# A change to a kernel

A Trainium2 kernel in Tile. Each change is traced through the code before it is run; then its result is given, and at the end why.

## The inputs

From the reference program:

~~~python
D_MODEL = 2048
BATCH = 1
SEQ = 256
DEPTH = 1
DEC_BATCH = 8
DEC_SEQ = 4
PAST_LEN = 2048
PAGE_SIZE = 128
LRU_WIDTH = D_MODEL // 2
LRU_BLOCKS = 8
LRU_BS = LRU_WIDTH // LRU_BLOCKS
LRU_C = 8.0
CONV_W = 4
GLA_HEADS = 4
GLA_DK = D_MODEL // 4 // GLA_HEADS
GLA_DV = D_MODEL // 2 // GLA_HEADS
GLA_RANK = 16
GLA_TAU = 16.0
GLA_CHUNK = 64
MLSTM_HEADS = 4
MLSTM_WIDTH = D_MODEL // 2
MLSTM_DH = MLSTM_WIDTH // MLSTM_HEADS
MLSTM_QKV_BS = 4
MLSTM_NB = MLSTM_WIDTH // MLSTM_QKV_BS
MLSTM_CHUNK = 64
D_FF = 4 * D_MODEL
N_BRANCH = 3
EPS = 1e-6
SPLIT_SIZES = (LRU_WIDTH, GLA_HEADS * GLA_DK, GLA_HEADS * GLA_DK, GLA_HEADS * GLA_DV, GLA_RANK,
               GLA_HEADS * GLA_DV, MLSTM_WIDTH, MLSTM_WIDTH, 2 * MLSTM_HEADS, N_BRANCH * D_MODEL)
D_IN = (LRU_WIDTH + 2 * GLA_HEADS * GLA_DK + 2 * GLA_HEADS * GLA_DV + GLA_RANK
        + 2 * MLSTM_WIDTH + 2 * MLSTM_HEADS + N_BRANCH * D_MODEL)
kernel_name = 'hybrid_rglru_gla_mlstm_decoder_step'
~~~

The reference program's inputs, by name, type and shape:

~~~text
x_prompt: float32 [1, 256, 2048]
x_sample: float32 [8, 4, 2048]
c_prompt: float32 [1, 2048]
c_sample: float32 [8, 2048]
state_lru_h: float32 [1, 8, 1024]
state_lru_conv: float32 [1, 8, 3, 1024]
state_gla: float32 [1, 8, 4, 128, 256]
state_mlstm_C: float32 [1, 8, 4, 256, 256]
state_mlstm_n: float32 [1, 8, 4, 256]
state_mlstm_m: float32 [1, 8, 4]
state_mlstm_conv: float32 [1, 8, 3, 1024]
w_ada: float32 [1, 2048, 12288]
b_ada: float32 [1, 12288]
g_norm1: float32 [1, 2048]
g_norm2: float32 [1, 2048]
w_in: float32 [1, 2048, 12312]
lru_conv_w: float32 [1, 4, 1024]
lru_conv_b: float32 [1, 1024]
lru_w_a: float32 [1, 8, 128, 128]
lru_b_a: float32 [1, 1024]
lru_w_x: float32 [1, 8, 128, 128]
lru_b_x: float32 [1, 1024]
lru_lam: float32 [1, 1024]
gla_w_g2: float32 [1, 16, 512]
gla_b_g: float32 [1, 512]
gla_g_norm: float32 [1, 256]
ml_conv_w: float32 [1, 4, 1024]
ml_conv_b: float32 [1, 1024]
ml_w_q: float32 [1, 256, 4, 4]
ml_w_k: float32 [1, 256, 4, 4]
ml_w_v: float32 [1, 256, 4, 4]
ml_b_if: float32 [1, 8]
ml_g_norm: float32 [1, 256]
w_br_lru: float32 [1, 1024, 2048]
w_br_gla: float32 [1, 1024, 2048]
w_br_ml: float32 [1, 1024, 2048]
w_out: float32 [1, 2048, 2048]
w_ff1: float32 [1, 2048, 8192]
w_ff2: float32 [1, 8192, 2048]
g_final: float32 [2048]
~~~

## The kernel

This version passes the check below. Parts that the changes do not touch are left out, as marked.

~~~python
import math
from contextlib import ExitStack, contextmanager, nullcontext
import concourse.bass as bass
import concourse.tile as tile
from concourse import mybir
from concourse._compat import with_exitstack
F32 = mybir.dt.float32
F32R = mybir.dt.float32r
AF = mybir.ActivationFunctionType
ALU = mybir.AluOpType
AX = mybir.AxisListType
P = 128
D = 2048
KT = D // P
NP = 256
NB = 8
TS = 4
NS = NB * TS
N = NP + NS
# ... lines 20 to 31 left out
def _offsets(spec):
    off, at = {}, 0
# ... lines 34 to 39 left out
B_LRU, B_Q, B_GATE, B_MX, B_MO, B_MG = 0, 2, 6, 8, 10, 12
@with_exitstack
def trunk(ctx, tc, io):
    nc = tc.nc
    PSUM = bass.MemoryType.PSUM
    V, S, G, T, Q = nc.vector, nc.scalar, nc.gpsimd, nc.tensor, nc.sync
    cp = ctx.enter_context(tc.tile_pool(name="cp", bufs=1))
    big = ctx.enter_context(tc.tile_pool(name="big", bufs=1))
    wp = ctx.enter_context(tc.tile_pool(name="wp", bufs=3))
    sp = ctx.enter_context(tc.tile_pool(name="sp", bufs=2))
    pm = ctx.enter_context(tc.tile_pool(name="pm", bufs=4, space=PSUM))
    px = ctx.enter_context(tc.tile_pool(name="px", bufs=2, space=PSUM))
    pi = ctx.enter_context(tc.tile_pool(name="pi", bufs=1, space=PSUM))
    pa = ctx.enter_context(tc.tile_pool(name="pa", bufs=1, space=PSUM))
    ring = ctx.enter_context(tc.tile_pool(name="ring", bufs=1))
# ... lines 55 to 59 left out
    def slot(i, dt=F32):
        shape = [P, 2, 8, N] if dt == F16 else [P, 8, N]
        return big.tile(shape, dt, tag=f"s{i}", name=nm(f"s{i}"))
    def flat(t):
        return t.rearrange("p a n -> p (a n)")
# ... lines 65 to 68 left out
    def sc(shape, tag, bufs=2):
# ... lines 70 to 72 left out
    first = 144
# ... lines 74 to 77 left out
    def Pm(n):
        a, w = POFF[n]
        return par[:, a:a + w]
    ident, eye = C("ident"), C("eye")
    ones = cp.tile([P, P], F32, tag="ones", name="ones")
# ... lines 83 to 95 left out
        def f(h):
            T.matmul(p[:, 0:w], ident[:, 32 * h:32 * h + 1].to_broadcast([P, P]), r[:, 0:w], start=True, stop=True)
        return f
    at = {"raw": (None,), "hi": (None,), "lo": (None,), "n": 0}
    bufs = {"raw": 3, "hi": 3, "lo": 3}
# ... lines 101 to 106 left out
            return sp.tile([P, 1028], dt, tag="st", name=nm("st"), bufs=2)[:, 0:1024]
# ... lines 108 to 110 left out
        return [weight_tile(n) for n in ("raw", "hi", "lo")]
    def stream(w, blk, act, kt, evac, g0=0, width=512, ahead=True, k0=0, kg=2, behind=None, banks=None):
        nm_t = width // P
        pss = banks or [pm.tile([P, 512], F32, tag="mm", name=nm("mm")) for _ in range(nm_t)]
        for g in range(k0 // kg, kt // kg):
            with tc.high_priority() if ahead else nullcontext():
                raw, hi, lo = (t.rearrange("p (k m) -> p k m", k=kg) for t in weight_tiles())
# ... lines 118 to 120 left out
                    pace["lo"] = V.tensor_tensor(out=lo, in0=raw, in1=hi.bitcast(F32), op=ALU.subtract)
            def part(m, kk, i):
                k = kg * g + kk
                ps, ms = pss[m][:, :N], slice(m * P, (m + 1) * P)
# ... lines 125 to 135 left out
            if behind and g == 1:
                for m in range(nm_t):
                    for kk in range(kg):
                        for i in range(2):
                            with tc.issue_after(pace["last"].ins):
                                part(m, kk, i)
            for m in range(nm_t):
                for kk in range(kg):
                    for i in range(2 if behind and g == 1 else 0, 3):
                        part(m, kk, i)
                if g == kt // kg - 1:
                    with tc.high_priority():
                        evac(m, pss[m][:, :N])
            yield
    def power_of_two(p, n, of, keep=None):
        q, t, u = (of[:, i:i + 1] for i in (4, 5, 6))
        V.tensor_reduce(out=q, in_=p[:, 0:n], axis=AX.X, op=ALU.add)
        if keep is not None:
# ... lines 154 to 158 left out
    def rows_total(of, n, p=None):
        p = misc() if p is None else p
        T.matmul(p[:, 0:n], words(ones, 1, BF16), words(of[:, 0:n], 1, BF16), start=True, stop=True)
# ... lines 162 to 164 left out
    def in_order():
        traced = nc.cur_bb.bb.instructions
        n = len(traced)
        yield
        for i in traced[n:]:
            if i.engine in queued:
                tc.add_manual_dep(i, queued[i.engine].name, mybir.DependencyInfo(mybir.DependencyClass.NoSync, mybir.DependencyReason.DATA),
                                  reason="in_order")
            if i.engine in (mybir.EngineType.PE, mybir.EngineType.Activation, mybir.EngineType.DVE):
                queued[i.engine] = i
    taken = {"n": 0, "of": 0}
    def bank():
        taken["n"] += 1
        return longp() if taken["of"] and taken["n"] % taken["of"] == 0 else pm.tile([P, 512], F32, tag="mm", name=nm("mm"))
    class Block:
        def __init__(self, w, blk, width, g0=0, by_act=(0, 2), branch=None):
            self.w, self.blk, self.g0, self.by_act, self.branch = w, blk, g0, by_act, branch
            self.nm_t, self.kg = width // P, 1024 // width
# ... lines 183 to 189 stand in the diff
        def scale(self):
            self.t, self.u = power_of_two(self.p, 4, self.of, None if self.branch is None else self.of[:, 0:1])
            if self.branch in pipe["sums"]:
                self.weigh()
        def weigh(self):
            z = pipe["sums"]["z"]
            V.scalar_tensor_tensor(z, self.of[:, 0:1], pipe["sums"][self.branch], z, ALU.mult, ALU.add)
# ... lines 197 to 203 stand in the diff
        def start(self, act, back, factor):
            if self.branch is not None:
                self.weigh()
            self.c = self.of[:, 7:8]
            V.scalar_tensor_tensor(self.c, self.t, factor, back, ALU.mult, ALU.mult)
            self.act = act
            self.ps = [bank() for _ in range(self.nm_t)]
        def multiply(self, g, hi, lo, ms, kks):
            hi, lo = (t_.rearrange("p (k m) -> p k m", k=self.kg) for t_ in (hi, lo))
            for m in ms:
                for kk in kks:
                    k = self.kg * g + kk
                    xh, xl = self.act(k)
                    for i, (a, x) in enumerate(((hi, xh), (hi, xl), (lo, xh))):
                        pace["last"] = T.matmul(self.ps[m][:, :N], a[:, kk, m * P:(m + 1) * P], x, start=k == 0 and i == 0,
                                                stop=k == 4 * self.kg - 1 and i == 2)
    pipe = {"blocks": [], "places": [], "raws": {}, "pairs": {}, "fetched": 0, "scanned": 0, "converted": 0, "totals": 0, "at": 0,
            "scan": 12, "total": 8, "now": None, "first": None, "before": {}, "after": {}, "sums": {}, "once": (), "when": {}}
    def pipe_fetch():
        while pipe["places"] and pipe["fetched"] < 4 * len(pipe["blocks"]):
            i = pipe["fetched"]
# ... lines 225 to 231 stand in the diff
            i = pipe["scanned"]
            pipe["blocks"][i // 4].scan(i % 4, pipe["raws"][i])
            pipe["scanned"] += 1
    def pipe_total(to):
        while pipe["totals"] < min(to + 1, len(pipe["blocks"])) and pipe["scanned"] >= 4 * pipe["totals"] + 4:
            pipe["blocks"][pipe["totals"]].total()
            pipe["totals"] += 1
    def pipe_convert(to):
        to = min(to, 4 * pipe["totals"] - 1, pipe["converted"] + 1)
        while pipe["converted"] <= to:
            i = pipe["converted"]
            b, g = pipe["blocks"][i // 4], i % 4
            if g == 0:
                b.scale()
            tag = ("uh", "hi", "lo")[i % 3]
            t = (wp if i % 3 else sp).tile([P, 2048], F16, tag=tag, name=nm("pair"), bufs=3)
# ... lines 248 to 261 stand in the diff
                with in_order():
                    with ahead():
                        for f in pipe["before"].pop(s, ()):
                            f()
                        if g == 0:
                            b.start(act, back() if callable(back) else back, factor)
                            pipe["now"] = b if pipe["total"] == 8 else None
                            if pre:
                                pre(b.c)
# ... lines 271 to 284 stand in the diff
                    del pipe["pairs"][s]
                    if pipe["first"]:
                        while pipe["first"] and pipe["when"].get(4 * pipe["totals"] + 3, s) <= s - 2 and 4 * pipe["totals"] - 8 <= s:
                            pipe_total(pipe["totals"])
                    elif not pipe["now"]:
                        pipe_total((s + pipe["total"]) // 4)
                    for f in pipe["after"].pop(s, ()):
# ... lines 292 to 298 stand in the diff
        for _ in gen:
            if pace["every"]:
                if pace["n"] >= 0:
                    step(pace["every"][pace["n"] % len(pace["every"])])
# ... lines 303 to 309 stand in the diff
    side = []
    def beside(g):
        side.append(g)
        return g
    def finish(g):
        while g in side:
            if next(g, side) is side:
                side.remove(g)
    ct, th9 = (t288()[:, 0:KT * 9].rearrange("p (k c) -> p k c", k=KT) for _ in range(2))
    Q.dma_start(ct, io["ct"])
    S.activation(th9, ct, AF.Tanh, scale=0.5)
    V.scalar_tensor_tensor(th9, th9, 1.0, ct, ALU.add, ALU.mult)
    silc = cp.tile([P, KT * 9 + 23], F32, tag="silc", name="silc")
    V.memset(silc[:, KT * 9:], 0.0)
    V.tensor_scalar(silc[:, 0:KT * 9].rearrange("p (k c) -> p k c", k=KT), th9, 0.5, None, ALU.mult)
    def words(a, i, dt):
        return a.bitcast(dt).rearrange("p (a two) -> p a two", two=2)[:, :, i]
    mod = cp.tile([P, 6, KT, 9], F32, tag="mod", name="mod")
    modf = mod.rearrange("p j k c -> p (j k c)")
    bada = Pm("bada").rearrange("p (j k) -> p j k", j=6)
    def by_feature(ps, h, n):
        t = t288()[:, 0:n]
        V.transpose(t, ps[:, 256 * h:256 * h + n])
        return t.rearrange("p (m c) -> p m c", c=32)
    slots = {"ids": (None,), "n": 1, "queue": Q}
    halves_of = []
    def raw_tile():
        i = slots["ids"][slots["n"] % len(slots["ids"])]
        slots["n"] += 1
        if i is None:
            return [ring.tile([P, 2048], F32, tag="ag", name=nm("ag"))]
        if i == "xh":
            halves_of.append(0)
            g = 2 * (len(halves_of) % 2)
            return [flat(big.tile([P, 4, N], F32, tag=f"xh{g + j}", name=nm("xc")))[:, 0:1024] for j in range(2)]
        if i == "st":
            return [sp.tile([P, 1028], F32, tag="st", name=nm("st"), bufs=2)[:, 0:1024] for _ in range(2)]
        if i == "uh":
            return [sp.tile([P, 2048], F16, tag="uh", name=nm("uh"), bufs=3).bitcast(F32) for _ in range(2)]
        return [flat(slot(i))[:, 0:2048]]
    def cond_product(name, load, each, cols, stat, finish, kt=KT):
        acc_ = []
        def products(raw, q):
            if not acc_:
                acc_.append(pa.tile([P, 512], F32, tag="pa", name=nm("pa")))
            ps = acc_[0]
# ... lines 356 to 379 left out
    def ada_finish(kind, n=8):
        def finish(h, pv):
# ... lines 382 to 384 left out
            if kind in (SC1, SC2):
                gg = Pm("g1" if kind == SC1 else "g2")
                V.scalar_tensor_tensor(o, o, 1.0, gg[:, r].unsqueeze(2).to_broadcast([P, n, 9]), ALU.add, ALU.mult)
        return finish
    wada = {k: io["wada"][i] for i, k in enumerate((GT1, SH2, SC2, GT2))}
    def silu_c(k):
        return silc[:, 9 * k:9 * k + 32]
    def ada(kind):
        def load(raw, k):
            if len(raw) == 2:
                for h in range(2):
                    slots["queue"].dma_start(raw[h], wada[kind][h, k])
            else:
                slots["queue"].dma_start(raw[0].rearrange("p (h m) -> p h m", h=2), wada[kind][:, k].rearrange("h p m -> p h m"))
        return cond_product(kind, load, 1, 2048, silu_c, ada_finish(kind))
    def ada_half(name, kind, h):
        def load(raw, q):
            for i, r in enumerate(raw):
                n = 2 // len(raw)
                a = 2 * q + n * i
                slots["queue"].dma_start(r.rearrange("p (k m) -> p k m", k=n), wada[kind][h, a:a + n].rearrange("k p m -> p k m"))
        return cond_product(name, load, 2, 1024, silu_c, lambda _, pv: ada_finish(kind)(h, pv))
    def ada_quarter(kind, h):
        def load(raw, q):
            n = 2048 // len(raw)
            for i, r in enumerate(raw):
                Q.dma_start(r, io["wq"][int(kind == SH1), h, q, :, n * i:n * i + n])
        return cond_product(f"{'sh' if kind == SH1 else 'sc'}{h}", load, 4, 512, silu_c, lambda _, pv: ada_finish(kind, 4)(h, pv))
    def shift_product(name, dst, base, each, step):
        nb = 2 * len(dst)
        def load(raw, q):
            for i in range(each):
                k = each * q + i
                w = io["win"][base:base + nb, k // 2, :, 512 * (k % 2):512 * (k % 2) + 512]
                Q.dma_start(raw[0][:, 512 * nb * i:512 * nb * (i + 1)].rearrange("p (b m) -> p b m", b=nb), w.rearrange("b p m -> p b m"))
        def add(d, o, last):
# ... lines 421 to 427 stand in the diff
        def end(h, pv):
            o = sc([P, 8, 9], "cor")
            V.tensor_copy(o, pv[:, :, 0:9])
            shifts.append(beside(add(dst[h], o, shifts[-1] if shifts else None)))
        return cond_product(name, load, each, 512 * nb, lambda k: modf[:, (SH1 * KT + k) * 9:(SH1 * KT + k) * 9 + 32], end, 4)
    done = set()
    held = []
    shifts = []
    def units():
        yield from ada_quarter(SC1, 0)
        for h in range(1, 4):
            yield from ada_quarter(SC1, h)
            yield from ada_quarter(SH1, h)
        yield from ada_quarter(SH1, 0)
        yield from shift_product("corb", (lx,), B_LRU, 2, 2)
        yield from shift_product("cora", (qk, vv), B_Q, 1, 1)
        yield from ada(GT1)
        for h in range(2):
            yield from ada_half(f"sj{h}", SH2, h)
        for h in range(2):
            yield from ada_half(f"sm{h}", SC2, h)
        for h in range(2):
            yield from ada_half(f"gt{h}", GT2, h)
    left = units()
    also = {}
    def load_one():
        u = next(left, None)
        if u:
            held.append((u[0], u[1](), u[2], u[3]))
    late = []
    def evaluate():
        while late:
            late.pop()()
    def visit(n=99):
        evaluate()
        for _ in range(min(n, len(held))):
            name, raw, products, end = held.pop(0)
            products(raw)
            if end:
                done.add(name)
                if name == "gt0":
                    late.append(end)
                else:
                    end()
    def step(cs):
        for c in cs:
            if c == "L":
                load_one()
            elif c == "E":
                evaluate()
            elif c in "VF":
                with tc.high_priority(), tc.issue_after(pace["last"].ins):
                    visit(4 if c == "F" else 99)
            elif c in also:
# ... lines 482 to 487 left out
            visit(len(names) - names[::-1].index(n) if n in names else 99)
    def sumsq(ps, x, k, s):
        if k == 0:
            S.activation(s, x, AF.Square)
            return
        sq = t288()
# ... lines 494 to 506 stand in the diff
        pace["sq"] = S.activation(sq, x, AF.Square)
        if 0 < k < KT - 4:
            G.tensor_tensor(out=s, in0=s, in1=sq, op=ALU.add)
        else:
            pair.append(sq)
        if k == KT - 1:
            with tc.issue_after(pace["last"].ins):
                for i, q in enumerate(pair):
                    T.matmul(ps[:, :N], ones, q, start=i == 0, stop=i == 4)
# ... lines 516 to 524 left out
    def rstd_of(ps):
        return inv_sqrt(row("lf"), ps[:, :N], bias=eps, scale=1.0 / D)
    def smp(a):
        return a[..., NP:N].rearrange("p k (b t) -> p k b t", b=NB)
    def split(dst_h, dst_l, src):
        n = src.shape[1]
        step = 2 if len(src.shape) == 3 else n
        for a in range(0, n, step):
            r = slice(a, min(a + step, n))
            S.activation(dst_h[:, r], src[:, r], AF.Copy)
# ... lines 535 to 542 left out
    xl = [big.tile([P, n, N], F32R, tag=f"xl{i}", name=nm("xl")) for i, n in enumerate((9, 7))]
# ... lines 544 to 546 left out
    ps = longp()
# ... lines 548 to 553 left out
        def f(m, p):
            S.copy(dst[:, base + m, :], p)
        return f
    slots.update(ids=(3, 4, 5, 6, 7, None, "st", "uh"), n=0)
    for u in range(4):
        load_one()
    for u in range(4):
        for k in range(2 * u, min(2 * u + 2, 4)):
            sq = t288()
# ... lines 563 to 573 left out
    def samples(x, r, kind, op, V=V):
        xs, h = x[:, :, NP:N], pair_in(xh, r.start)[:, :, NP:N]
        V.tensor_tensor(out=smp(x), in0=smp(x), in1=mod[:, kind, r, 1:9].unsqueeze(3).to_broadcast([P, 2, NB, TS]), op=op)
# ... lines 577 to 581 left out
        return V.tensor_tensor(out=low(r.start, 2)[:, :, NP:N], in0=xs, in1=h.bitcast(F32), op=ALU.subtract)
    def scale(k, order=None):
# ... lines 584 to 587 left out
        def now(e):
# ... lines 589 to 609 left out
        V.tensor_tensor(out=x[:, :, NP:N], in0=x[:, :, NP:N], in1=rs[:, NP:N].unsqueeze(1).to_broadcast([P, 2, NS]), op=ALU.mult)
# ... lines 611 to 640 left out
        V.tensor_tensor(out=smp(x), in0=smp(x), in1=sh_u[:, r, 1:9].unsqueeze(3).to_broadcast([P, 2, NB, TS]), op=ALU.add)
        V.tensor_copy(h, xs)
        V.tensor_tensor(out=x16[0][:, r, 1, NP:N], in0=xs, in1=h, op=ALU.subtract)
# ... lines 644 to 670 left out
        def f(m, p):
            d = dst[:, base + m, :]
            V.tensor_tensor(out=d, in0=d, in1=p, op=ALU.add)
# ... lines 674 to 681 left out
    def norm_part():
        for k in range(2 * len(sums) + 4, 2 * len(sums) + 6):
            sq = ssq if k == 4 else t288()
# ... lines 685 to 720 left out
    also.update(X=more_x, N=norm_part)
# ... lines 722 to 725 left out
    def conv_tile(x, y, w, b, m):
        S.activation(y[:, m, 0:NP], x[:, m, 0:NP], AF.Identity, bias=b[:, m:m + 1], scale=w[:, m, 3:4])
# ... lines 728 to 730 left out
    def conv(x, y, w, b, state, cout, scr, tiles=range(8)):
        w = w.rearrange("p (k j) -> p k j", k=8)
        f = flat(scr)
# ... lines 734 to 753 left out
            conv_tile(x, y, w, b, m)
            yield
    def lru():
        while not shifts or shifts[0] in side:
            yield
        def log_sigmoid():
            lam = Pm("lam")
# ... lines 761 to 787 stand in the diff
        for m in range(4):
            conv_tile(lx, uc, Pm("lcw").rearrange("p (k j) -> p k j", k=8), Pm("lcb"), m)
            yield
            next(rest, None)
            yield
        hb, ls2, ls4 = res
# ... lines 794 to 796 left out
        wa = flat(wax)[:, 0:1024].rearrange("p (n d) -> p n d", n=8)
        wx = flat(wax)[:, 1024:2048].rearrange("p (n d) -> p n d", n=8)
        G.dma_start(flat(wax)[:, 0:2048], io["lruw"])
        yield from conv(lx, uc, Pm("lcw"), Pm("lcb"), "lst", "o_lconv", slot(1), range(4, 8))
        thr, thi, tt = slot(5), slot(0), slot(1)
        aa = thr
        ps = {}
        for n in range(8 + 2):
            if n >= 2:
                i = n - 2
                for j, t in ((0, thr), (1, thi)):
                    S.activation(t[:, i, :], ps.pop((i, j))[:, :N], AF.Tanh, bias=hb[:, j, i:i + 1], scale=0.5)
                S.activation(tt[:, i, :], thr[:, i, :], AF.Tanh, bias=ls2[:, i:i + 1], scale=ls2[:, i:i + 1])
                S.activation(aa[:, i, :], thr[:, i, :], AF.Exp, bias=ls4[:, i:i + 1], scale=ls4[:, i:i + 1])
            if n < 8:
                for j, w in ((0, wa), (1, wx)):
                    ps[n, j] = misc()
                    T.matmul(ps[n, j][:, :N], w[:, n, :], uc[:, n, :], start=True, stop=True)
# ... lines 815 to 825 left out
        st = sc([P, 8, NB], "lh0", 1)
        V.tensor_tensor(out=st, in0=aa[:, :, NP:N:TS], in1=Pm("h0").rearrange("p (k b) -> p k b", k=8), op=ALU.mult)
        V.tensor_tensor(out=thi[:, :, NP:N:TS], in0=thi[:, :, NP:N:TS], in1=st, op=ALU.add)
# ... lines 829 to 831 left out
        for h in range(8):
            r = slice(h * N, (h + 1) * N)
            V.tensor_tensor_scan(flat(hh)[:, r], flat(aa)[:, r], flat(thi)[:, r], 0.0, ALU.mult, ALU.add)
# ... lines 835 to 837 left out
        G.tensor_copy(ho[:, :, 0:1], hh[:, :, NP - 1:NP])
        G.tensor_copy(ho[:, :, 1:9], hh[:, :, NP + 3:N:TS])
        G.dma_start(io["o_lh"], ho)
        yield from measured(ylru, hh, slot(0, F16), "lam0", 0)
    ready_ = []
    def branches():
# ... lines 844 to 850 stand in the diff
        y16 = dst
        for h in range(4):
            S.activation(pipe["junk"][:, 0:2 * N], flat(src[:, 2 * h:2 * h + 2]), AF.Square, accum_out=of[:, h:h + 1])
            if h == 1:
                yield
        yield
        p = rows_total(of, 4)
        yield
        t, u = power_of_two(p, 4, of, of[:, 0:1])
        V.tensor_scalar(of[:, 0:1], of[:, 0:1], 16.0, None, ALU.mult)
        if branch == 0:
            z.append(sc([P, 8], "lam3", 1))
            V.memset(z[0], 0.0)
            pipe["sums"]["z"] = z[0][:, 0:1]
        pipe["sums"][branch] = of[:, 0:1]
        for h in range(4):
            r = slice(2 * h, 2 * h + 2)
            S.activation(y16[:, 0, r], src[:, r], AF.Copy, scale=u)
# ... lines 869 to 877 left out
    for w, first_, n in ((io["win2"], 0, 4),):
        pipe["blocks"] += [Block(w, first_ + i, 256) for i in range(n)]
    def branch_blocks(br, w):
        gates_of = [[Block(io["win2"], 2 * (B_MG - B_GATE + 4 * br + b) + i, 256) for i in range(2)] for b in range(4)]
        outs = [Block(io[w], b, 512, branch=br) for b in range(4)]
        if br == 0:
            pipe["blocks"] += [*sum(gates_of, []), *outs]
        else:
            for g, o in zip(gates_of, outs):
                pipe["blocks"] += [*g, o]
    branch_blocks(0, "wbl")
    pipe["blocks"] += [Block(io["win2"], 2 * (B_MX - B_GATE) + i, 256) for i in range(4)]
    branch_blocks(1, "wbg")
    pipe["blocks"] += [Block(io["win2"], 2 * (B_MO - B_GATE) + i, 256) for i in range(4)]
    branch_blocks(2, "wbm")
    pipe["blocks"] += [Block(io["wout"], i, 256) for i in range(8)]
    for hb in range(9):
        if hb < 8:
            pipe["blocks"] += [Block(io["wf1"], 4 * hb + i, 256, by_act=(0,)) for i in range(4)]
        if hb:
            pipe["blocks"] += [Block(io["wf2"], i, 512, g0=4 * (hb - 1), by_act=(0, 2, 3)) for i in range(4)]
    xlw, wsum = [], []
    wn_of = sc([P, 8], "sums", 6)
    def pipe_begin():
        assert len(last16) == 1
# ... lines 903 to 916 stand in the diff
            S.activation(pipe["junk"][:, 0:512], wn_[:, 0:512], AF.Square, accum_out=wn_of[:, 0:1])
            rows_total(wn_of, 1, p[:, 400:401])
            pipe_convert(0)
    blocks = [(B_Q, qk, 0), (B_Q + 1, qk, 4), (B_Q + 2, vv, 0), (B_Q + 3, vv, 4), (B_LRU, lx, 0), (B_LRU + 1, lx, 4)]
    every(". X X X NL NL NNL NNLF LL L LF L L L LF L L L LF L L L L FL L L L . FL L L L . FL L ZL FL L L . V" + 8 * " .")
    also.update(Z=lambda: slots.update(ids=(5, 6, None, 7), n=0))
    beside(finals())
    halves_ = beside(halves16())
    for q in range(4):
        for i, (b, dst, base) in enumerate(blocks if q < 3 else blocks[4:] + blocks[:4]):
# ... lines 927 to 931 left out
            banks = [misc(), misc()] + [pm.tile([P, 512], F32, tag="mm", name=nm("mm")) for _ in range(2)] if i % 2 else None
# ... lines 933 to 935 left out
            if q == 3 and i == 1:
                lru_ = beside(branches())
                wn_ = sp.tile([P, 1028], F32, tag="st", name=nm("st"), bufs=2)
                Q.dma_start(wn_[:, 0:512], io["wsm"])
    drain("cora")
    visit()
    every("")
    slots.update(queue=G)
    hselr = cp.tile([P, 4], F32R, tag="hselr", name="hselr")
    with tc.issue_after(pace["hi"].ins):
        S.activation(hselr, C("hsel"), AF.Copy)
# ... lines 947 to 953 stand in the diff
        pipe_fetch()
        pipe_convert(3)
        pipe_convert(3)
        pipe_scan(7)
    def narrow_parts():
        wt, wu = power_of_two(wsum[0][:, 400:401], 1, wn_of)
        V.tensor_tensor(out=wn_of[:, 7:8], in0=wt, in1=back1(), op=ALU.mult)
        S.activation(wnh, wn_[:, 0:512], AF.Copy, scale=wu)
        V.scalar_tensor_tensor(wnl, wn_[:, 0:512], wu, wnh, ALU.mult, ALU.subtract)
    sm = cp.tile([P, N], F32, tag="sm", name="sm")
    def narrow():
        p = wsum[0]
        for i in range(4):
            for n, (a, b) in enumerate(((wnh, 0), (wnh, 1), (wnl, 0))):
                for j in range(4):
                    k = 4 * i + j
                    T.matmul(p[32 * j:32 * j + 32, :N], a[:, 32 * k:32 * k + 32], act_x(k)[b], start=i == 0 and n == 0, stop=i == 3 and n == 2)
        S.activation(sm, p[:, :N], AF.Copy, scale=wn_of[:, 7:8])
    sg = slot(2)
    def gate_silu(m, p, c):
        z, th = t288(), t288()
# ... lines 975 to 982 stand in the diff
    def softlog(dst, p, bias, tmp):
        S.activation(tmp, p, AF.Abs, bias=bias)
        V.tensor_scalar(dst, p, bias, 0.0, ALU.add, ALU.min)
    def by_sequence(qm, q):
        G.memset(qm, 0.0)
        G.tensor_copy(qm.rearrange("p n (b j) -> p n b j", b=NB)[:, :, :, 0:TS], q)
# ... lines 989 to 994 left out
        V.tensor_tensor(out=dst, in0=src.unsqueeze(1).to_broadcast([P, 4, NS]), in1=C("head").unsqueeze(2).to_broadcast([P, 4, NS]), op=ALU.mult)
# ... lines 996 to 1005 left out
    def rounded(dst, src):
        S.activation(dst[0], src, AF.Copy)
        V.tensor_tensor(out=dst[1], in0=src, in1=dst[0].bitcast(F32), op=ALU.subtract)
        return dst
    K_LO, V_LO = ((32, 64), (96, 128)), ((64, 128),)
    def spread(vx, v, half):
        for b in range(4 * half, 4 * half + 4):
            S.activation(vx[:, b], v.bitcast(F32), AF.Copy, scale=C("bcol")[:, b:b + 1])
    def steps(at):
        for s in range(max(at) + 1):
            for f in at.get(s, ()):
                f()
            yield
    def squares(dst, o):
        t = t288(), t288()
        for e in range(2):
            S.activation(t[e], o[:, e], AF.Square)
        V.tensor_tensor(out=dst, in0=t[0], in1=t[1], op=ALU.add)
# ... lines 1024 to 1030 left out
        V.tensor_tensor(out=t[:, 1], in0=r, in1=t[:, 0].bitcast(F32), op=ALU.subtract)
# ... lines 1032 to 1037 left out
        V.tensor_tensor(out=z[:, a], in0=z[:, a], in1=p[:, :N].unsqueeze(1).to_broadcast([P, 2, N]), op=ALU.mult)
# ... lines 1039 to 1044 left out
    def gla():
# ... lines 1046 to 1061 left out
        V.tensor_tensor(out=g_cs[:, 0:4], in0=g_cs[:, 0:4], in1=ee[:, 0:4], op=ALU.subtract)
# ... lines 1063 to 1072 left out
        V.tensor_tensor(out=dp, in0=csp[:, :, :, 63:64].to_broadcast([P, 4, 4, 64]), in1=csp, op=ALU.subtract)
        css, ds_ = smp(cs), smp(d_)
        V.tensor_tensor(out=ds_, in0=css[:, :, :, 3:4].to_broadcast([P, 4, NB, TS]), in1=css, op=ALU.subtract)
# ... lines 1076 to 1083 left out
        S.activation(d_, d_, AF.Exp, scale=TAU)
        kd = kk_[:, 0:4, :]
        V.tensor_tensor(out=kd, in0=ke, in1=d_, op=ALU.mult)
        yield
        V.tensor_tensor(out=ke, in0=ke, in1=ee[:, 4:8], op=ALU.mult)
# ... lines 1089 to 1110 left out
        V.tensor_tensor(out=asb, in0=p[:, P:P + NS], in1=C("slo"), op=ALU.max)
# ... lines 1112 to 1141 left out
        for h in range(5):
            if h < 4:
                st = sp.tile([P, 1028], F32, tag="st", name=nm("st"), bufs=2)[:, 0:1024].rearrange("p (c e) -> p c e", c=4)
# ... lines 1145 to 1176 left out
        sq = [bb[:, h * N:h * N + N] for h in range(4)]
# ... lines 1178 to 1180 left out
        tiles, vxs, pos = {}, {}, {}
        def first():
# ... lines 1183 to 1187 left out
            tiles[n] = sp.tile([P, 1028], F32, tag="st", name=nm("st"), bufs=2)
            G.dma_start(tiles[n][:, 0:1024], io["gla"][n])
# ... lines 1190 to 1222 left out
        at = {}
# ... lines 1224 to 1266 left out
                gt = ring.tile([P, 2048], F32, tag="ag", name=nm("ag"))[:, 0:4 * N].rearrange("p (k n) -> p k n", k=4)
# ... lines 1268 to 1309 left out
    slots.update(ids=(None, 7), n=0)
# ... lines 1311 to 1327 left out
        S.activation(rt, rt, AF.Exp, scale=-1.0)
        S.activation(rt, rt, AF.Ln, bias=1.0)
        yield
        V.tensor_tensor(out=lf, in0=lf, in1=rt, op=ALU.subtract)
        V.tensor_tensor_scan(gc, one, lf, 0.0, ALU.mult, ALU.add)
        yield
        V.tensor_tensor(out=ar, in0=ar, in1=gc, op=ALU.subtract)
# ... lines 1335 to 1338 left out
        V.tensor_tensor(out=rt[:, NP:N:TS], in0=ar[:, NP:N:TS], in1=m0, op=ALU.max)
# ... lines 1340 to 1342 left out
        V.tensor_tensor(out=gm, in0=gc, in1=mr, op=ALU.add)
# ... lines 1344 to 1349 left out
        S.activation(xr, gm, AF.Exp, scale=-1.0)
# ... lines 1351 to 1354 left out
        V.tensor_tensor(out=bt(rt[:, NP:N]), in0=bt(ar[:, NP:N]), in1=mrs[:, :, 3:4].to_broadcast([P, NB, TS]), op=ALU.subtract)
# ... lines 1356 to 1359 left out
        V.tensor_tensor(out=bt(srow[:, 2, :]), in0=m0.unsqueeze(2).to_broadcast([P, NB, TS]), in1=mrs, op=ALU.subtract)
# ... lines 1361 to 1365 left out
        V.tensor_tensor(out=srow, in0=srow, in1=eye.unsqueeze(1).to_broadcast([P, 3, NS]), op=ALU.mult)
        scol = sc([P, 3], "scol", 1)
        V.tensor_reduce(out=scol, in_=srow, axis=AX.X, op=ALU.add)
        csm = sc([P, 4, NB], "csm", 1)
        V.tensor_tensor(out=csm, in0=csr.unsqueeze(1).to_broadcast([P, 4, NB]), in1=C("hsel").unsqueeze(2).to_broadcast([P, 4, NB]), op=ALU.mult)
# ... lines 1371 to 1381 left out
        gates_.update(mr=mr, xr=xr, scol=scol, csb=csb, col=col)
# ... lines 1383 to 1388 left out
    def mlstm():
# ... lines 1390 to 1403 left out
        V.tensor_tensor(out=w4, in0=Pm("wk4").rearrange("p (n c d) -> p n c d", n=8, c=4),
                        in1=Pm("wq").rearrange("p (n d) -> p n d", n=8).unsqueeze(2).to_broadcast([P, 8, 4, 4]), op=ALU.mult)
        V.tensor_reduce(out=wqk, in_=w4, axis=AX.X, op=ALU.add)
# ... lines 1407 to 1469 left out
        S.activation(psb, psb, AF.Exp, scale=-1.0)
        V.tensor_tensor(out=psb, in0=psb, in1=C("smask"), op=ALU.mult)
# ... lines 1472 to 1485 left out
        V.tensor_tensor(out=qt.rearrange("p (h i) -> p h i", h=4), in0=p[:, 0:256].rearrange("p (h i) -> p h i", h=4),
                        in1=cib.unsqueeze(2).to_broadcast([P, 4, 2 * NS]), op=ALU.mult)
        V.transpose(e0[:, 2048:2304], qt)
        V.tensor_tensor(out=psb, in0=psb, in1=pc[:, 0:NS], op=ALU.mult)
# ... lines 1490 to 1513 left out
                cst = sp.tile([P, 1028], F32, tag="st", name=nm("st"), bufs=2)
# ... lines 1515 to 1544 left out
        V.tensor_tensor(out=vn, in0=C("head").unsqueeze(2).to_broadcast([P, 4, NB]), in1=C("bcol").unsqueeze(1).to_broadcast([P, 4, NB]), op=ALU.mult)
# ... lines 1546 to 1549 left out
        s9 = flat(slot(9))
        mn = sc([P, 2], "gn5", 1)
        V.tensor_scalar(mn, Pm("mn"), 0.5, None, ALU.mult)
        sq = [row(n) for n in ("ar", "mr", "rt", "rr")]
        rs = []
        tiles, vxs, pos = {}, {}, {}
# ... lines 1556 to 1565 left out
            tiles[n] = sp.tile([P, 1028], F32, tag="st", name=nm("st"), bufs=2) if i < 2 else s9[:, 1028 * (i - 2):1028 * (i - 1)]
# ... lines 1567 to 1589 left out
        def update(n):
            h, q = n // 4, n % 4
            s4 = tiles[n].rearrange("p (b d e) -> p b d e", b=2, d=2)
            for i in range(2):
                b = 2 * q + i
                pu = misc().rearrange("p (d e) -> p d e", d=2)
                for d in range(2):
                    T.matmul(pu[:, d], kp[:, h, d * P:(d + 1) * P], vxs[h][:, b, :], start=True, stop=True)
                for d in range(2):
                    s = s4[:, i, d, 0:256]
                    V.scalar_tensor_tensor(s, s, csb[:, h, b:b + 1], pu[:, d], ALU.mult, ALU.add)
                s = s4[:, i, :, 256]
                V.scalar_tensor_tensor(s, s, csb[:, h, b:b + 1], pnb[:, h, :, b], ALU.mult, ALU.add)
# ... lines 1603 to 1615 left out
        at = {}
        def do(s, f, *a):
            at.setdefault(s, []).append(lambda: f(*a))
        def pair(k):
# ... lines 1620 to 1643 left out
        def last():
# ... lines 1645 to 1668 left out
    slots.update(ids=(None,), n=0, queue=Q)
# ... lines 1670 to 1674 left out
    slots.update(ids=(None, "st", 5), n=0)
# ... lines 1676 to 1678 left out
    slots.update(ids=("xh", "xh", 8, 9, None, "st", 6, 7, "xh", "xh", 8, 9, 2, 3, None, "st"), n=0)
# ... lines 1680 to 1691 left out
        V.tensor_tensor(out=t.rearrange("p (b t) -> p b t", b=NB), in0=z[:, NP:N].rearrange("p (b t) -> p b t", b=NB),
                        in1=mod[:, kind, k, 1:9].unsqueeze(2).to_broadcast(bc), op=ALU.mult)
# ... lines 1694 to 1747 left out
    def hidden_rows(hb):
        of = hof[hb % 2]
        S.activation(of[:, 8:16], of[:, 8:16], AF.Square, accum_out=of[:, 0:1])
    def hidden_total(hb):
        tail["p"] = misc()
        T.matmul(tail["p"][:, 0:1], ones, hof[hb % 2][:, 0:1], start=True, stop=True)
    def hidden_part(hb, i):
        if i == 0:
            hback[hb] = power_of_two(tail["p"], 1, hof[hb % 2])
        r = slice(2 * i, 2 * i + 2)
        hi, lo = (hx[hb % 2][:, j, r] for j in range(2))
        S.activation(hi, h[:, r], AF.Copy, scale=hback[hb][1])
        V.scalar_tensor_tensor(lo, h[:, r], hback[hb][1], hi, ALU.mult, ALU.subtract)
    def ev_1(hb):
        def ev(i, p, c):
            r = t288()
            S.activation(r, p, AF.Relu, scale=c)
            S.activation(h[:, i, :], r, AF.Square, accum_out=hof[hb % 2][:, 8 + i:9 + i])
# ... lines 1766 to 1771 left out
    def ev_2(hb):
        def ev(k, p, c):
            a = facc[k // 8][:, k % 8, :]
            if hb == 0:
                S.activation(a, p, AF.Copy, scale=c)
                return
            x = x2[k // 8][:, k % 8, :]
            if hb < 7:
                V.scalar_tensor_tensor(a, p, c, a, ALU.mult, ALU.add)
                if hb == 6:
# ... lines 1782 to 1785 left out
                V.tensor_scalar(g, g, c, None, ALU.mult)
            resid(x, p, GT2, k)
            sumsq_last(tail["pss"], x, k, tail["ssum"])
            if k < KT - 4:
                S.activation(x, x, AF.Copy, scale=Pm("gf")[:, k:k + 1])
        return ev
# ... lines 1792 to 1798 stand in the diff
    for i in range(4):
        pipe["before"][s0 + i] = [lambda k=k: second_norm(k) for k in range(4 * i, 4 * i + 4)]
    slots.update(ids=(9, None, "st"), n=0)
    every("E L . . L . . L . . . . . . . . . . . . . . . . . . . . . . . . . . . . . . . . . . . . . V . .")
    for hb in range(9):
        if hb < 8:
            run(feed(4, lambda k: (y16[k // 4][:, 0, k % 4, :], y16[k // 4][:, 1, k % 4, :]), ev_1(hb), xback, by_k=hb == 0))
            s = pipe["at"]
            at_ = pipe["after"]
            hidden_rows(hb)
            at_.setdefault(s, []).append(lambda hb=hb: hidden_total(hb))
            for i in range(4):
                at_.setdefault(s + 1 + 2 * i, []).append(lambda hb=hb, i=i: hidden_part(hb, i))
        if hb == 1:
            facc.extend((slot(6), slot(7)))
        if hb == 7:
            drain("gt1")
        if hb == 8:
            tail.update(pss=pa.tile([P, 512], F32, tag="pa", name=nm("pa")), ssum=row("gc"))
        if hb:
            x = hx[(hb - 1) % 2]
            run(feed(4, lambda k, x=x: (x[:, 0, k, :], x[:, 1, k, :]), ev_2(hb - 1), lambda hb=hb: hback[hb - 1][0]))
    with tc.issue_after(pace["sq"].ins):
        for k in range(12, 14):
            x = x2[1][:, k - 8, :]
            S.activation(x, x, AF.Copy, scale=Pm("gf")[:, k:k + 1])
    rs = rstd_of(tail["pss"])
    for i, (a, b) in enumerate(((0, 1), (1, 3), (3, 6), (6, 8), (8, 11), (11, 14), (14, 16))):
        t = x2[a // 8][:, a % 8:(b - 1) % 8 + 1, :]
        with tc.high_priority():
            if b <= 14:
                V.tensor_tensor(out=t, in0=t, in1=rs.unsqueeze(1).to_broadcast([P, b - a, N]), op=ALU.mult)
            else:
                for k in range(a, b):
                    x = x2[1][:, k - 8, :]
                    V.scalar_tensor_tensor(x, x, Pm("gf")[:, k:k + 1], rs, ALU.mult, ALU.mult)
            (Q, S)[i % 2].dma_start(io["o_y"][:, a:b, :], t)
OUTS = {"o_y": (P, KT, N), "o_lh": (P, 8, 9), "o_lconv": (P, 8, 27), "o_mconv": (P, 8, 27), "o_gla_p": (P, 4, 256),
# ... lines 1837 to 1857 left out
def kernel(**inputs):
# ... lines 1859 to 1870 left out
    def flat(v):
        return v.reshape(v.shape[0], -1)
# ... lines 1873 to 1931 left out
~~~

## The check

Each version is built for the chip and then run in the instruction-level simulator with its race detector on. The run must end, and the outputs must be finite and agree with the reference within bounds. A version can fail by a data race, a semaphore race, a deadlock, NaN or inf, wrong values, a read of memory that it has not written, or a refusal by the build. The simulator fills memory that was never written with NaN and refuses most reads of bytes that still belong to an earlier tile. Tile gives a tile its slot at its first write; tiles of one tag take their slots in the order in which the code first writes them, while other ready work may be reordered; a deadlock over slots is found when the kernel is built.

## Change 1, to the kernel above

~~~diff
--- before.py
+++ after.py
@@ -183,7 +183,9 @@
         def scan(self, g, raw):
             if g == 0:
                 self.of = sc([P, 8], "sums", 6)
-            pace["hi"] = S.activation(pipe["junk"], raw, AF.Square, accum_out=self.of[:, g:g + 1])
+            if pace["scan"]:
+                pace["hi"] = pace["scan"]
+            pace["scan"] = S.activation(pipe["junk"], raw, AF.Square, accum_out=self.of[:, g:g + 1])
         def total(self):
             p = pipe["first"].pop(0) if pipe["first"] else pipe["now"].ps[-1][:, N:N + 4] if pipe["now"] else None
             self.p = rows_total(self.of, 4, p)
@@ -197,7 +199,7 @@
             self.branch = None
         def convert(self, g, raw, hi, lo):
             if g in self.by_act:
-                pace["hi"] = S.activation(hi, raw, AF.Copy, scale=self.u)
+                pace["scan"] = S.activation(hi, raw, AF.Copy, scale=self.u)
             else:
                 V.tensor_scalar(hi, raw, self.u, None, ALU.mult)
             pace["lo"] = V.scalar_tensor_tensor(lo, raw, self.u, hi, ALU.mult, ALU.subtract)
@@ -225,7 +227,7 @@
             b, raw = pipe["blocks"][i // 4], pipe["places"].pop(0)
             Q.dma_start(raw, b.w[b.blk, b.g0 + i % 4])
             pipe["raws"][i] = raw
-            pipe["when"][i] = pipe["at"] if i > 8 else -2
+            pipe["when"][i] = pipe["at"] if i > 14 else i // 4 - 1
             pipe["fetched"] += 1
     def pipe_scan(to):
         while pipe["scanned"] <= to and pipe["scanned"] < pipe["fetched"]:
@@ -248,14 +250,40 @@
             pipe["pairs"][i] = t[:, 0:1024], t[:, 1024:2048]
             raw = pipe["raws"].pop(i)
             b.convert(g, raw, *pipe["pairs"][i])
-            if i not in pipe["once"]:
+            if all(raw is not o for o in pipe["once"]):
                 pipe["places"].append(raw)
             pipe["converted"] += 1
             pipe_fetch()
     def ahead():
         return tc.high_priority(offset=1000000)
     def feed(count, act, evac, back, factor=1.0, pre=None, by_k=None):
-        for j in range(count):
+        if by_k:
+            s = pipe["at"]
+            two = pipe["blocks"][s // 4:s // 4 + 2]
+            for g in range(4):
+                with in_order():
+                    with ahead():
+                        for f in pipe["before"].pop(s + g, ()):
+                            f()
+                        for b in two if g == 0 else ():
+                            b.start(act, back() if callable(back) else back, factor)
+                            pipe["now"] = None
+                        pipe_convert(s + (7, 9, 10, 11)[g])
+                        pipe_scan(s + 2 * g + pipe["scan"])
+                    for kk in range(two[0].kg):
+                        for i, b in enumerate(two):
+                            b.multiply(g, *pipe["pairs"][s + 4 * i + g], range(b.nm_t), (kk,))
+                    if g == 3:
+                        with ahead():
+                            for i, b in enumerate(two):
+                                for m in range(b.nm_t):
+                                    evac(i * b.nm_t + m, b.ps[m][:, :N], b.c)
+                    for i in range(2):
+                        del pipe["pairs"][s + 4 * i + g]
+                    pipe_total((s + 2 * g + pipe["total"]) // 4)
+                pipe["at"] += 2
+                yield
+        for j in range(2 if by_k else 0, count):
             for g in range(4):
                 s = pipe["at"]
                 b = pipe["blocks"][s // 4]
@@ -271,14 +299,10 @@
                         pipe_convert(s + 7)
                         pipe_scan(s + pipe["scan"])
                     ms, kks = range(b.nm_t), range(b.kg)
-                    if by_k and j == 0:
-                        for kk in kks:
-                            b.multiply(g, *pipe["pairs"][s], ms, (kk,))
                     for m in ms:
                         if pipe["now"] and g == 0 and m == ms[-1] and not pipe["first"]:
                             pipe_total(s // 4 + 2)
-                        if not (by_k and j == 0):
-                            b.multiply(g, *pipe["pairs"][s], (m,), kks)
+                        b.multiply(g, *pipe["pairs"][s], (m,), kks)
                         if g == 3:
                             with ahead():
                                 evac(j * b.nm_t + m, b.ps[m][:, :N], b.c)
@@ -292,7 +316,7 @@
                         f()
                 pipe["at"] += 1
                 yield
-    pace = {"every": (), "n": 0, "last": None}
+    pace = {"every": (), "n": 0, "last": None, "scan": None}
     def every(p, skip=0):
         pace.update(every=p.split(), n=-skip)
     def run(gen):
@@ -303,7 +327,7 @@
                 pace["n"] += 1
             for g in list(side):
                 with tc.high_priority(), ExitStack() as behind:
-                    for e in ("last", "prod") if pipe["at"] else ("last", "lo", "hi", "prod"):
+                    for e in ("last", "lo", "hi", "prod"):
                         behind.enter_context(tc.issue_after(pace[e].ins))
                     if next(g, side) is side:
                         side.remove(g)
@@ -421,7 +445,7 @@
             while last in side:
                 yield
             for m in range(8):
-                V.tensor_scalar(d[:, m, 0:NP], d[:, m, 0:NP], o[:, m, 0:1], None, ALU.add)
+                S.activation(d[:, m, 0:NP], d[:, m, 0:NP], AF.Identity, bias=o[:, m, 0:1])
                 if m % step == step - 1:
                     yield
             G.tensor_tensor(out=smp(d), in0=smp(d), in1=o[:, :, 1:9].unsqueeze(3).to_broadcast([P, 8, NB, TS]), op=ALU.add)
@@ -494,13 +518,13 @@
         pace["sq"] = S.activation(sq, x, AF.Square)
         if k < KT - 3:
             G.tensor_tensor(out=s, in0=s, in1=sq, op=ALU.add)
-            sq = s
-        elif k == KT - 3:
-            pair.append(sq)
-        elif k == KT - 2:
-            V.tensor_tensor(out=sq, in0=sq, in1=pair.pop(), op=ALU.add)
-        if k in (KT - 4, KT - 2, KT - 1):
-            pace["sum"] = T.matmul(ps[:, :N], ones, sq, start=k == KT - 4, stop=k == KT - 1)
+            return
+        pair.append(sq)
+        if k == KT - 2:
+            V.tensor_tensor(out=sq, in0=sq, in1=pair.pop(0), op=ALU.add)
+        if k == KT - 1:
+            for i, q in enumerate((s, pair.pop(0), pair.pop(0))):
+                pace["sum"] = T.matmul(ps[:, :N], ones, q, start=i == 0, stop=i == 2)
     pair = []
     def sumsq_last(ps, x, k, s):
         sq = s if k == 0 else t288()
@@ -761,27 +785,28 @@
             e, s, z, a_ = (sc([P, 8], f"lam{i}", 1) for i in range(4))
             S.activation(e, lam, AF.Abs)
             S.activation(e, e, AF.Exp, scale=-1.0)
-            V.tensor_scalar(s, e, 2.0, None, ALU.add)
+            G.tensor_scalar(s, e, 2.0, None, ALU.add)
             V.reciprocal(s, s)
-            V.tensor_tensor(out=s, in0=s, in1=e, op=ALU.mult)
-            V.tensor_tensor(out=z, in0=s, in1=s, op=ALU.mult)
-            V.memset(a_, 1.0 / 19)
+            G.tensor_tensor(out=s, in0=s, in1=e, op=ALU.mult)
+            G.tensor_tensor(out=z, in0=s, in1=s, op=ALU.mult)
+            G.memset(a_, 1.0 / 19)
             for n in range(8, -1, -1):
-                V.tensor_tensor(out=a_, in0=a_, in1=z, op=ALU.mult)
-                V.tensor_scalar(a_, a_, 1.0 / (2 * n + 1), None, ALU.add)
+                G.tensor_tensor(out=a_, in0=a_, in1=z, op=ALU.mult)
+                G.tensor_scalar(a_, a_, 1.0 / (2 * n + 1), None, ALU.add)
                 if n in (6, 3):
                     yield
-            V.tensor_tensor(out=a_, in0=a_, in1=s, op=ALU.mult)
+            G.tensor_tensor(out=a_, in0=a_, in1=s, op=ALU.mult)
             ls = sc([P, 8], "lam4", 1)
-            V.tensor_scalar(ls, lam, 0.0, None, ALU.min)
-            V.scalar_tensor_tensor(ls, a_, -2.0, ls, ALU.mult, ALU.add)
+            G.tensor_scalar(ls, lam, 0.0, None, ALU.min)
+            G.tensor_scalar(a_, a_, -2.0, None, ALU.mult)
+            G.tensor_tensor(out=ls, in0=ls, in1=a_, op=ALU.add)
             yield
             ls2, ls4 = sc([P, 8], "lam5", 1), sc([P, 8], "lam6", 1)
-            V.tensor_scalar(ls2, ls, 2.0, None, ALU.mult)
-            V.tensor_scalar(ls4, ls, 4.0, None, ALU.mult)
+            G.tensor_scalar(ls2, ls, 2.0, None, ALU.mult)
+            G.tensor_scalar(ls4, ls, 4.0, None, ALU.mult)
             hb = sc([P, 2, 8], "hb", 1)
-            V.tensor_scalar(hb[:, 0, :], Pm("ba"), 0.5, None, ALU.mult)
-            V.tensor_scalar(hb[:, 1, :], Pm("bx"), 0.5, None, ALU.mult)
+            G.tensor_scalar(hb[:, 0, :], Pm("ba"), 0.5, None, ALU.mult)
+            G.tensor_scalar(hb[:, 1, :], Pm("bx"), 0.5, None, ALU.mult)
             res.extend((hb, ls2, ls4))
         res, rest = [], log_sigmoid()
         uc = slot(4)
@@ -844,7 +869,12 @@
         yield from lru()
         while not ready_:
             yield
-        yield from gla()
+        g = gla()
+        for _ in range(7):
+            next(g)
+            next(g)
+            yield
+        yield from g
     z = []
     def measured(y, src, dst, tag, branch):
         of = sc([P, 8], tag, 1)
@@ -903,14 +933,14 @@
         xlw.append(big.tile([P, 9 * N], F32, tag="xl0", name=nm("xw")))
         pipe["junk"] = xlw[0][:, 2048:2560].bitcast(BF16)
         once = [sp.tile([P, 2048], F16, tag="uh", name=nm("uh"), bufs=3).bitcast(F32) for _ in range(2)]
-        pipe["once"] = (2, 3)
+        pipe["once"] = once
         pipe["places"] += [xlw[0][:, 0:1024], xlw[0][:, 1024:2048], *once]
         with in_order(), ahead():
             pipe_fetch()
     def pipe_first():
         p = longp()
         wsum.append(p)
-        pipe["first"] = [p[:, N + 4 * i:N + 4 * i + 4] for i in range(6)]
+        pipe["first"] = [p[:, N + 4 * i:N + 4 * i + 4] for i in range(8)]
         with in_order(), ahead():
             pipe_scan(3)
             pipe_total(0)
@@ -947,7 +977,9 @@
     halve_rest(3, last16.pop())
     xlw.append(big.tile([P, 2048], F32, tag="xl1", name=nm("xw")))
     raw3 = [wp.tile([P, 1024], F32, tag="raw", name=nm("raw"), bufs=3) for _ in range(3)]
-    pipe["places"] += [*raw3, xlw[1][:, 0:1024], xlw[1][:, 1024:2048]]
+    spare = [t[:, 1024 * i:1024 * i + 1024] for t in (flat(slot(6)), flat(slot(7))) for i in range(2)]
+    pipe["once"] = [*pipe["once"], *spare]
+    pipe["places"][0:0] = [*raw3, xlw[1][:, 0:1024], xlw[1][:, 1024:2048], *spare]
     w16 = wn_.bitcast(F16)
     wnh, wnl = (w16[:, 1024 + 512 * i:1536 + 512 * i] for i in range(2))
     with in_order(), ahead():
@@ -975,8 +1007,8 @@
         S.activation(z, p, AF.Copy, scale=c)
         S.activation(th, z, AF.Tanh, scale=0.5)
         V.scalar_tensor_tensor(sg[:, m, :], th, 1.0, z, ALU.add, ALU.mult)
-    every("L L L L V . . .")
-    slots.update(ids=(6, 7, "st", None), n=0)
+    every("L . V . . .")
+    slots.update(ids=(None,), n=0)
     pipe["after"][7] = [narrow]
     pipe["before"][2] = [narrow_parts]
     run(feed(4, act_x, gate_silu, back1))
@@ -1792,7 +1824,7 @@
     big8, big3 = flat(slot(8)), flat(slot(3))
     pipe["places"] += [t[:, 1024 * i:1024 * i + 1024] for t in (big8, big3) for i in range(2)]
     pipe.update(scan=14, total=10, now=None)
-    taken["of"] = 5
+    taken.update(of=5, n=0)
     scaled(3)
     rs = rstd_of(pss)
     s0 = pipe["at"]
~~~

### Trace

1. Hunks in order.
 - `scan` and `convert` move their markers to `pace["scan"]`; `pace["hi"]` lags one scan.
 - `pipe["when"]` gets new constants for items up to 14.
 - `once` becomes objects instead of indices.
 - `feed` runs two blocks in parallel for `by_k`.
 - `run` always queues side work behind four markers.
 - The shift add moves from V to S.
 - `sumsq` emits three matmuls at k = 15.
 - `log_sigmoid` mostly moves to G.
 - `gla` takes two steps per yield for seven yields.
 - `pipe["first"]` grows from 6 to 8 column groups.
 - Four `spare` halves of slots 6 and 7 enter `places`.
 - The ada load pattern thins to the ring only, and `taken` restarts at 0.

2. Markers. Can `pace["hi"]` be missing or None? The streams set it earlier, since `issue_after(pace["hi"].ins)` already stands before `hselr`. `if pace["scan"]` guards the first scan. These edges point to instructions traced earlier, so they form a cycle only if a slot successor is traced before its predecessor's last use. The slots need counting.

3. Places. `pipe_begin` offers four and fetches items 0..3. `pipe_convert(0)` frees xlw0's first half, which takes item 4. The list is then empty, so `places[0:0]` equals an append. Nine new places take items 5..13: raw3 for 5,6,7, xl1 for 8,9, spare for 10..13. `pipe_convert(3)` converts 1 and 2, and freeing item 1's half fetches 14. That matches `i > 14`. Items 2 and 3 are the `uh` objects, and `raw is not o` compares the same objects that went through `raws`. They are not reused, as before.

4. Spare memory. slot(6) holds 8*288 = 2304 floats, so two halves of 1024 fit. The earlier product loads on those tags are consumed by `drain("cora")` and `visit()`. Spares are last read by `convert` of item 13. Would an ada load take slot 6 or 7 before that? `slots.update(ids=(None,), n=0)` removes both during this feed. The slots of `gla` are left out; the earlier version also put whole loads in 6 and 7 during these steps.

5. First trips of the feed, totals = 1 and converted = 4.
 - s=0 and 1 convert nothing.
 - At the end of s=2, `when[7]` = 0 <= 0, so block 1 is totalled.
 - s=3 converts 4 and 5, then `when[11]` = 1 allows block 2.
 - s=4 converts 6,7; s=5 converts 8,9; s=6 converts 10,11; s=7 converts 12,13.
 - Item 15 is fetched at s=3 by the freeing of item 4, so block 3 is totalled at s=5 with scan reaching 17.

 Each step finds its pair. Nine pair slots exist: item 9 needs item 0's, item 13 needs item 4's, all already multiplied. No starvation appears.

6. Columns of `first`. The eighth ends at 288+32 = 320, below 400 where the narrow sum sits and inside 512. Does a `start=True` there clear bits of `narrow`'s open group? The Trainium skill's PSUM page says `first_mm` clears the whole bank on the quadrants written. `narrow` issues its whole group inside one function, and `in_order` chains PE instructions; totals fall before or after it, and data survive a bit clear. Blocks 6 and 7 are totalled at s=16 and s=20 by `4 * pipe["totals"] - 8 <= s`, extending this `longp` tile. Whether another `longp()` is written before s=21 lies in left-out lines; the printed ones show `bank()` taking it only with `taken["of"]` set.

7. `sums` has six buffers. Block 5 is scanned from s=8, after `narrow` at 7 has read `wn_of`, and block 0 is finished. Live: wn_of at most, plus blocks 1..5. Fits.

8. The parallel feed, B = s/4, width 256, so kg = 4 and nm_t = 2. On entry s+6 is converted and B+2 totalled by `(s-1+10)//4`.
 - g=0 converts s+7 and uses s and s+4.
 - g=1 converts s+8 (slot of s-1) and s+9 (slot of s, read at g=0).
 - g=2 converts s+10 in s+4's slot; g=3 converts s+11 in s+5's.
 - Next, s+12 and s+13 use slots of s+6 and s+1, both read.

 Always a predecessor whose reads are traced.

9. `sums` there: scan reaches s+6+14 = s+20, the first item of block B+5, while B is still open. Six blocks B..B+5, six buffers. That is exactly enough.

10. Totals use `misc()`, pool px with two banks. g=1 scales B+2 then totals B+3. g=3 totals B+4 because `(s+16)//4` = B+4 and scanned is s+21. B+3 and B+4 are pending: two banks. The next trip converts s+12, which scales B+3, before another total; B+4 is scaled at s+10 before B+5 is totalled. `hidden_total` takes a bank only after the whole hb=0 feed. No third bank is demanded.

11. Accumulator banks. Four pm tiles serve the two blocks, and `n=0` makes only the fifth `longp()`, traced after `rstd_of(pss)`. Flags: `start=k == 0 and i == 0` and stop at k=15 per bank, each bank one group. Evac indices are 0,1,2,3, and j resumes at 2. `before` keys s0..s0+3 are popped by `s + g`, so `second_norm` of k=4g..4g+3 precedes its reading. `at` ends at s+8. No printed `after` key falls inside s0..s0+7.

12. `sumsq`. s sums k=0..12; at 14 the square of 13 is added into 14's; at 15 the matmuls take s, 14 and 15. Every term enters once and `pair` ends empty. The tile of 14 lives until 15, one evac later in the same block; 13 lived as long before. A use of `pace["sum"]` between k=12 and 15 would be in unseen lines.

13. Engine moves. G operands are SBUF tiles and a memset; the log1p series is unchanged, with -2*a_ formed before the add into ls. GpSimd to GpSimd dependencies across cores stay on each partition's own core, and the framework adds waits anyway. S Identity with a `[P,1]` fp32 bias gives the same sum. The `gla` loop needs 14 yields; its long body with `steps` makes exhaustion unlikely.

14. Loads. L at 0, 6, 12 and V at 2, 8, 14 leave nothing held in the single ring tile. Fewer GT1 units are done early; what loads the rest lies in left-out lines. The hb pattern shifts by four steps, and `drain("gt1")` remains.

15. Weighing: no printed line produces a fault. The tightest new points are the two pending px banks, closed by `b.scale()` at the next convert, and six `sums` tiles. The riskiest new access is the spare halves in slots 6 and 7, closed by `ids=(None,)` and conversion by s=7. Remaining risk is a slot or `longp` conflict in unseen lines, which would appear as a deadlock. The forecast is a pass.

Verdict before the run: it passes the check (chance of passing: 77 in 100).

### Result

The version passed the check. It also gave the right result on a Trainium2 chip.

## Why change 1 passed

A near version deadlocked:

~~~text
DeadlockException: Deadlock detected!
Tile s9_542_4423 (needed by I-4431, InstMemset from kernel.py::1020) is waiting for a slot of tag 's9' of pool 'big' (bufs=1); all of that tag's slots are held by s9_23_201.
Tile s7_475_3633 (needed by I-3634, InstDMACopy from kernel.py::422) is waiting for a slot of tag 's7' of pool 'big' (bufs=1); all of that tag's slots are held by s7_387_2780.
Tile ag_505_4051 (needed by I-4052, InstDMACopy from kernel.py::422) is waiting for a slot of tag 'ag' of pool 'ring' (bufs=1); all of that tag's slots are held by ag_486_3817.
[cut]
~~~

From that version to this one:

~~~diff
--- before.py
+++ after.py
@@ -251,5 +251,5 @@
             raw = pipe["raws"].pop(i)
             b.convert(g, raw, *pipe["pairs"][i])
-            if i not in pipe["once"]:
+            if all(raw is not o for o in pipe["once"]):
                 pipe["places"].append(raw)
             pipe["converted"] += 1
@@ -522,6 +522,5 @@
         pair.append(sq)
         if k == KT - 2:
-            pair.append(pair.pop(0))
-            V.tensor_tensor(out=pair[0], in0=pair[0], in1=pair.pop(1), op=ALU.add)
+            V.tensor_tensor(out=sq, in0=sq, in1=pair.pop(0), op=ALU.add)
         if k == KT - 1:
             for i, q in enumerate((s, pair.pop(0), pair.pop(0))):
@@ -935,5 +934,5 @@
         pipe["junk"] = xlw[0][:, 2048:2560].bitcast(BF16)
         once = [sp.tile([P, 2048], F16, tag="uh", name=nm("uh"), bufs=3).bitcast(F32) for _ in range(2)]
-        pipe["once"] = (2, 3)
+        pipe["once"] = once
         pipe["places"] += [xlw[0][:, 0:1024], xlw[0][:, 1024:2048], *once]
         with in_order(), ahead():
@@ -980,5 +979,5 @@
     raw3 = [wp.tile([P, 1024], F32, tag="raw", name=nm("raw"), bufs=3) for _ in range(3)]
     spare = [t[:, 1024 * i:1024 * i + 1024] for t in (flat(slot(6)), flat(slot(7))) for i in range(2)]
-    pipe["once"] = (2, 3, 9, 10, 11, 12)
+    pipe["once"] = [*pipe["once"], *spare]
     pipe["places"][0:0] = [*raw3, xlw[1][:, 0:1024], xlw[1][:, 1024:2048], *spare]
     w16 = wn_.bitcast(F16)
~~~

The easiest place to break is the loan of slots 6 and 7. Items 0 to 3 take the first four places and item 4 takes the half that item 0 frees. `raw3` then serves 5, 6 and 7, `xlw[1]` serves 8 and 9, and the four `spare` halves serve 10 to 13.

The near version listed `(2, 3, 9, 10, 11, 12)`, whose last four indices are each one too low. Item 9 would drop the second half of `xlw[1]`. Item 13, in the second half of slot 7, would reach `pipe["places"].append(raw)`. That half would then be fetched into again and again, so the old slot 7 tile would keep accesses traced after its next user's first write. The message fits: `s7_475_3633` waits while `s7_387_2780` holds the only slot. That `s7_387_2780` is the tile cut into `spare` is likely. The `s9` and `ag` waits probably follow from it; the cut message does not show the links.

This version keeps the objects in `pipe["once"]` and appends only if `all(raw is not o for o in pipe["once"])`. All four spare halves are used once, whatever item gets them. The other differing lines, in `sumsq`, add the square of k = 13 into the tile of k = 14 in both versions, so they do not bear on the deadlock. The rule comes from the code and message: with `bufs=1`, a borrowed slot must leave the pool of places before its tag is written again.

The trace in hindsight. The forecast was right. Step 3's assignment, items 10 to 13 in `spare`, is correct and was the count that decides the case. It applied `raw is not o` only to items 2 and 3. Steps 4 and 15 closed the slots with `ids=(None,)` and item 13's conversion, without following the halves past `places.append`, so the reasons are partial.

Step 8's entry claim, "B+2 totalled", needs `total` at 10 beforehand. The printed default 8 gives B+1, which still suffices for item s+7. Steps 6, 12, 13 and 14 leaned on unseen lines or likelihood. The pass settles their build-time slot doubts.

To carry over. When a change lends tagged tiles to a recycling list, number the items that land in each borrowed piece and check that every piece is withheld after its last intended use. A list of item indices must match that assignment exactly.
